# A change to a kernel

A Trainium2 kernel in Tile for eight cores. Each change is traced through the code before it is run; then its result is given, and at the end why.

## The reference

~~~python
import jax, jax.numpy as jnp
from jax import lax
import numpy as np
D_MODEL = 1024
BATCH = 1
SEQ = 512
DEPTH = 2
N_META = 16
BLOCK_Q = 128
N_HEADS_SB = 8
N_HEADS_FOX = 8
HEAD_DIM = D_MODEL // (N_HEADS_SB + N_HEADS_FOX)
D_SB = N_HEADS_SB * HEAD_DIM
D_FOX = N_HEADS_FOX * HEAD_DIM
D_IN_ATTN = 3 * D_SB + 3 * D_FOX + N_HEADS_FOX
D_FF = 2816
POOL_WINDOWS = (2, 4, 8, 16)
N_POOL_GROUPS = len(POOL_WINDOWS)
POOL_GROUP = D_MODEL // N_POOL_GROUPS
RMS_EPS = 1e-6
N_EVEN = (DEPTH + 1) // 2
N_ODD = DEPTH // 2
kernel_name = "hybrid_stickbreak_fox_pool_macaron"
def rms_norm(x, g):
    xf = x.astype(jnp.float32)
    y = xf * lax.rsqrt(jnp.mean(xf * xf, axis=-1, keepdims=True) + RMS_EPS)
    return (y * g.astype(jnp.float32)).astype(x.dtype)
def swiglu(h, w_in, w_out):
    u = h @ w_in
    gate, up = u[..., :D_FF], u[..., D_FF:]
    return (jax.nn.silu(gate) * up) @ w_out
def attn_mixer(h, w_in, b_f, w_out):
    B, L, _ = h.shape
    proj = h @ w_in
    offs = np.cumsum([0, D_SB, D_SB, D_SB, D_FOX, D_FOX, D_FOX])
    def heads(i, n):
        t = proj[..., offs[i]:offs[i + 1]]
        return t.reshape(B, L, n, HEAD_DIM).transpose(0, 2, 1, 3)
    qa, ka, va = heads(0, N_HEADS_SB), heads(1, N_HEADS_SB), heads(2, N_HEADS_SB)
    qb, kb, vb = heads(3, N_HEADS_FOX), heads(4, N_HEADS_FOX), heads(5, N_HEADS_FOX)
    f_logit = proj[..., offs[6]:]
    log_f = jax.nn.log_sigmoid(f_logit.astype(jnp.float32) + b_f.astype(jnp.float32))
    c = jnp.cumsum(log_f, axis=1).transpose(0, 2, 1)
    scale = HEAD_DIM ** -0.5
    starts = [0] + list(range(N_META, L, BLOCK_Q))
    ends = starts[1:] + [L]
    out_sb, out_fox = [], []
    for q0, q1 in zip(starts, ends):
        tpos = jnp.arange(q0, q1)[:, None]
        spos = jnp.arange(q1)[None, :]
        strict = spos < tpos
        causal = spos <= tpos
        z = jnp.einsum('bhqd,bhkd->bhqk', qa[:, :, q0:q1], ka[:, :, :q1]).astype(jnp.float32) * scale
        log_not = jnp.where(strict, jax.nn.log_sigmoid(-z), 0.0)
        rest = lax.cumsum(log_not, axis=3, reverse=True) - log_not
        a_w = jnp.where(strict, jnp.exp(jax.nn.log_sigmoid(z) + rest), 0.0)
        out_sb.append(jnp.einsum('bhqk,bhkd->bhqd', a_w.astype(va.dtype), va[:, :, :q1]))
        s = jnp.einsum('bhqd,bhkd->bhqk', qb[:, :, q0:q1], kb[:, :, :q1]).astype(jnp.float32) * scale
        s = s + c[:, :, q0:q1, None] - c[:, :, None, :q1]
        p = jax.nn.softmax(jnp.where(causal, s, -jnp.inf), axis=-1)
        out_fox.append(jnp.einsum('bhqk,bhkd->bhqd', p.astype(vb.dtype), vb[:, :, :q1]))
    o_sb = jnp.concatenate(out_sb, axis=2).transpose(0, 2, 1, 3).reshape(B, L, D_SB)
    o_fox = jnp.concatenate(out_fox, axis=2).transpose(0, 2, 1, 3).reshape(B, L, D_FOX)
    return jnp.concatenate([o_sb, o_fox], axis=-1) @ w_out
def pool_mixer(h, w_pool, scale):
    B, L, _ = h.shape
    hf = h.astype(jnp.float32).reshape(B, L, N_POOL_GROUPS, POOL_GROUP)
    cs0 = jnp.concatenate([jnp.zeros((B, 1, N_POOL_GROUPS, POOL_GROUP), jnp.float32),
                           jnp.cumsum(hf, axis=1)], axis=1)
    t = jnp.arange(L)
    pooled = []
    for g, w in enumerate(POOL_WINDOWS):
        cg = cs0[:, :, g]
        upper = cg[:, 1:]
        lower = jnp.concatenate([jnp.zeros((B, w - 1, POOL_GROUP), jnp.float32),
                                 cg[:, :L - w + 1]], axis=1)
        cnt = jnp.minimum(t + 1, w).astype(jnp.float32)[None, :, None]
        pooled.append((upper - lower) / cnt - hf[:, :, g])
    p = jnp.stack(pooled, axis=2).astype(h.dtype)
    y = jnp.einsum('blgc,gcd->blgd', p, w_pool).reshape(B, L, D_MODEL)
    return y * scale
def setup_float32(seed: int = 0) -> dict:
    key = jax.random.key(0)
    ks = jax.random.split(key, 20)
    f32 = jnp.float32
    nrm = lambda k, shp, s: jax.random.normal(k, shp, f32) * s
    return {
        "x": nrm(ks[0], (BATCH, SEQ, D_MODEL), 1.0),
        "meta_tokens": nrm(ks[1], (N_META, D_MODEL), 1.0),
        "g_ffn1": 1.0 + nrm(ks[2], (DEPTH, D_MODEL), 0.02),
        "w_ffn1_in": nrm(ks[3], (DEPTH, D_MODEL, 2 * D_FF), D_MODEL ** -0.5),
        "w_ffn1_out": nrm(ks[4], (DEPTH, D_FF, D_MODEL), D_FF ** -0.5),
        "g_mix": 1.0 + nrm(ks[5], (DEPTH, D_MODEL), 0.02),
        "g_ffn2": 1.0 + nrm(ks[6], (DEPTH, D_MODEL), 0.02),
        "w_ffn2_in": nrm(ks[7], (DEPTH, D_MODEL, 2 * D_FF), D_MODEL ** -0.5),
        "w_ffn2_out": nrm(ks[8], (DEPTH, D_FF, D_MODEL), D_FF ** -0.5),
        "w_attn_in": nrm(ks[9], (N_EVEN, D_MODEL, D_IN_ATTN), D_MODEL ** -0.5),
        "b_forget": 2.0 + nrm(ks[10], (N_EVEN, N_HEADS_FOX), 0.1),
        "w_attn_out": nrm(ks[11], (N_EVEN, D_SB + D_FOX, D_MODEL), (D_SB + D_FOX) ** -0.5),
        "w_pool": nrm(ks[12], (N_ODD, N_POOL_GROUPS, POOL_GROUP, POOL_GROUP), POOL_GROUP ** -0.5),
        "pool_scale": 1.0 + nrm(ks[13], (N_ODD, D_MODEL), 0.02),
        "g_final": 1.0 + nrm(ks[14], (D_MODEL,), 0.02),
    }
def reference_float32(x, meta_tokens, g_ffn1, w_ffn1_in, w_ffn1_out, g_mix, g_ffn2,
              w_ffn2_in, w_ffn2_out, w_attn_in, b_forget, w_attn_out,
              w_pool, pool_scale, g_final):
    B = x.shape[0]
    meta = jnp.broadcast_to(meta_tokens[None].astype(x.dtype), (B, N_META, D_MODEL))
    h = jnp.concatenate([meta, x], axis=1)
    for layer in range(DEPTH):
        h = h + 0.5 * swiglu(rms_norm(h, g_ffn1[layer]), w_ffn1_in[layer], w_ffn1_out[layer])
        u = rms_norm(h, g_mix[layer])
        i = layer // 2
        if layer % 2 == 0:
            h = h + attn_mixer(u, w_attn_in[i], b_forget[i], w_attn_out[i])
        else:
            h = h + pool_mixer(u, w_pool[i], pool_scale[i])
        h = h + 0.5 * swiglu(rms_norm(h, g_ffn2[layer]), w_ffn2_in[layer], w_ffn2_out[layer])
    return rms_norm(h, g_final)[:, N_META:]
_drawn_inputs = setup_float32
def setup_float32(seed=0):
    import zlib
    import numpy as np
    out = dict(_drawn_inputs(seed))
    spreads = {}
    factors = {'g_ffn1': 4.646,
     'g_mix': 3.177,
     'g_ffn2': 5.957,
     'b_forget': 49.592,
     'pool_scale': 18.685,
     'g_final': 8.22}
    for name, (base, spread) in spreads.items():
        noise = np.random.default_rng([zlib.crc32(name.encode()), seed]).standard_normal(out[name].shape)
        drawn = base * np.exp(spread * noise) if base else spread * noise
        out[name] = __import__('jax').numpy.asarray(drawn.astype(out[name].dtype))
    for name, factor in factors.items():
        out[name] = (out[name] * factor).astype(out[name].dtype)
    return out
def setup_inputs():
    return {k: jnp.asarray(v).astype(jnp.bfloat16) for k, v in setup_float32(0).items()}
def reference(**inputs):
    out = reference_float32(**{k: v.astype(jnp.float32) for k, v in inputs.items()})
    return jax.tree.map(lambda v: v.astype(jnp.bfloat16), out)
~~~

## The kernel

This version passes the check below. Parts that the changes do not touch are left out, as marked.

~~~python
# ... lines 1 to 3 stand in the diff
ACT = mybir.ActivationFunctionType
ALU = mybir.AluOpType
AX = mybir.AxisListType
BF = mybir.dt.bfloat16
F32 = mybir.dt.float32
TH = 264
OWN = 33
HALO = 15
EXT = OWN + HALO
FF = 352
CH = [(0, 3), (3, 6), (6, 8)]
NEG = -1.0e30
# ... lines 16 to 23 left out
class K:
# ... lines 25 to 27 left out
    def pt(self, shape, dt, name, tag=None):
        if tag is None:
            return self.ph.tile(shape, dt, name=name)
        return self.ph.tile(shape, dt, name=name, tag=tag, bufs=2)
    def phase(self, name):
        return self.tc.tile_pool(name=name, bufs=1, reuse_waits="tile")
    def sb(self, shape, dt, name, tag=None, bufs=None):
        if tag is None:
            return self.one.tile(shape, dt, name=name)
        if shape[-1] in (EXT, 8 * HALO, TH + HALO):
            return self.ph.tile(shape, dt, name=name, tag=tag, bufs=2)
        return self.rot.tile(shape, dt, name=name, tag=tag)
    def ps(self, name, dt=F32, aux=False):
        n = 512 if dt == F32 else 1024
        pool = self.psx if aux else self.psm
        return pool.tile([128, n], dt, name=name, tag="x" if aux else "m")
    def evac(self, out, in_, scale=None):
        nc = self.nc
        self.alt ^= 1
        if self.alt:
            if scale is None:
                nc.scalar.copy(out, in_)
            else:
                nc.scalar.activation(out, in_, ACT.Copy, scale=scale)
        else:
            if scale is None:
                nc.vector.tensor_copy(out, in_)
            else:
                nc.vector.tensor_scalar(out, in_, scale, None, ALU.mult)
# ... lines 57 to 68 stand in the diff
        nc.vector.memset(self.oinv[:], 1.0 / 1024.0)
        self.eps = self.sb([1, 2, EXT], BF, "eps")
        nc.vector.memset(self.eps[:, 0, :], EPS_HI)
        nc.vector.memset(self.eps[:, 1, :], EPS_LO)
        zero = self.sb([128, 128], F32, "zero")
        g = nc.gpsimd
        nc.vector.memset(self.onesf[:], 1.0)
        nc.vector.memset(zero[:], 0.0)
        nc.vector.memset(self.ones[:], 1.0)
        nc.vector.memset(self.mones[:], -1.0)
# ... lines 79 to 87 stand in the diff
        nc, ins = self.nc, self.ins
        self.vt = vt = self.sb([64, 128], BF, "vt")
        self.vnames = ["f10", "f11", "m0", "m1", "f20", "f21", "ps", "fin"]
        for i, n in enumerate(("g_ffn1", "g_mix", "g_ffn2")):
            nc.scalar.dma_start(out=vt[16 * i:16 * i + 16, :], in_=ins[n].rearrange("l (c p) -> (l c) p", p=128))
        nc.scalar.dma_start(out=vt[48:56, :], in_=ins["pool_scale"][0].rearrange("(c p) -> c p", p=128))
        nc.scalar.dma_start(out=vt[56:64, :], in_=ins["g_final"].rearrange("(c p) -> c p", p=128))
    def vectors(self):
        nc = self.nc
        pv = self.ps("pv", BF, aux=True)
        nc.tensor.transpose(pv[:, 0:64], self.vt[:], self.ident[0:64, 0:64])
        gv = self.sb([128, 64], F32, "gv")
        nc.vector.tensor_copy(gv[:], pv[:, 0:64])
        self.g = {n: gv[:, 8 * i:8 * i + 8] for i, n in enumerate(self.vnames)}
    def win_load(self, name, layer, tag, split=8):
        nc = self.nc
        w = self.wp3.tile([128, 8, 704], BF, name=tag, tag="wi")
        src = self.ins[name][layer].rearrange("(c p) (t f) -> p c t f", p=128, t=2)
        step = 8 // split
        out = []
        def piece(c):
            def go():
                nc.sync.dma_start(out=w[:, c, :].rearrange("p (t f) -> p t f", t=2), in_=src[:, c, :, bass.ds(self.pid * FF, FF)])
            return w[0:1, c, 0:1], go
        return w, [piece(c) for c in range(8)]
    def wout_load(self, name, layer, tag):
        nc = self.nc
        w = self.wp3.tile([128, 3, 1024], BF, name=tag, tag="wo")
        src = self.ins[name][layer]
        def piece(m):
            n = min(128, FF - 128 * m)
            def go():
                nc.sync.dma_start(out=w[0:n, m, :], in_=src[128 * m:128 * m + n])
            return w[0:1, m, 0:1], go
        return w, [piece(m) for m in range(3)]
    def pump(self, n=1):
        for _ in range(n):
            if self.loads:
                touch, go = self.loads.pop(0)
                self.nc.vector.memset(touch, 0.0)
                go()
    def start(self):
# ... lines 130 to 134 left out
        nc.sync.dma_start(out=e[16:32], in_=x[bass.ds(((self.pid + 7) & 7) * OWN + 17, 16)])
        nc.sync.dma_start(out=e[32:49], in_=x[bass.ds(self.pid * OWN, 17)])
        nc.sync.dma_start(out=self.own[1][:], in_=x[bass.ds(self.pid * OWN + 248, OWN)])
    def selector(self):
        nc = self.nc
        si = self.sb([49, OWN], mybir.dt.int32, "si")
        nc.gpsimd.iota(si[:], [[-1, OWN]], base=0, channel_multiplier=1)
# ... lines 142 to 144 left out
        nc.gpsimd.iota(pi[:], [[1, 8]], base=0, channel_multiplier=0)
# ... lines 146 to 148 left out
        nc.vector.tensor_copy(self.pf[:], pq[:, bass.ds(self.pidv, 1)])
        off = self.sb([128, 1], F32, "off")
# ... lines 151 to 157 left out
        self.sel = self.sb([49, OWN], BF, "sel")
# ... lines 159 to 170 left out
        for _ in range(n):
# ... lines 172 to 178 left out
        for _ in range(2):
# ... lines 180 to 194 left out
    def ffn(self, key, rhs, w, wo, ext=None, tanh=False):
        nc = self.nc
        lo = 0 if ext is None else HALO
        act = self.sb([128, 3, TH + lo], BF, f"act{key}", tag=f"act{lo}")
        if ext == 0:
            nc.gpsimd.memset(act[:, :, 0:HALO], 0.0)
        elif ext == 1:
            nc.gpsimd.tensor_copy(act[0:96, :, 0:HALO], self.act0[0:96, :, TH:TH + HALO])
            nc.gpsimd.tensor_copy(act[96:128, 0:2, 0:HALO], self.act0[96:128, 0:2, TH:TH + HALO])
        self.act0 = act
        for m in range(3):
            n = min(128, FF - 128 * m)
            gp, up = self.ps(f"g{key}{m}"), self.ps(f"u{key}{m}")
            for dst, off in ((gp, 0), (up, FF)):
                for c in range(8):
                    o = off + 128 * m
                    nc.tensor.matmul(dst[0:n, 0:TH], w[:, c, o:o + n], rhs(c), start=c == 0, stop=c == 7)
                if off == 0:
                    yield
            self.glu(key, act[:, :, lo:TH + lo], m, gp, up, tanh)
            yield
        w_ = OWN + lo
        self.P[key] = P = [self.sb([128, 8, 4, w_], BF, f"P{key}{k}", tag=f"P{k}{w_}") for k in range(2)]
        for f in range(8):
            op = self.ps(f"o{key}{f}")
            for m in range(3):
                n = min(128, FF - 128 * m)
                nc.tensor.matmul(op[:, 0:TH + lo], wo[0:n, m, 128 * f:128 * f + 128], act[0:n, m, :], start=m == 0, stop=m == 2)
            a = op[:, 0:TH + lo]
            src = bass.AP(a.tensor, a.offset, [a.ap[0], [OWN, 8], [1, w_]])
            self.evac(P[f // 4][:, :, f % 4, :], src, 0.25 if tanh else 0.5)
            if f == 3:
                self.Q[key] = [self.reduce(key + "0", P[0], w_)]
            if f == 7:
                self.Q[key].append(self.reduce(key + "1", P[1], w_))
            yield
    def reduce(self, key, P, n):
        q = self.sb([128, 4 * n], BF, f"q{key}", tag=f"q{key[-1]}{n}")
        src = P[:].rearrange("p s c j -> p s (c j)")
        with self.tc.collective(replica_groups=G8, shared_outs=[q[:]], shared_ins=[P[:]], sems=1) as cc:
            (recv,) = cc.sems
            inc = cc.remote_dma_broadcast_einops(q[:], src, remote_sem=recv, reduce="R p S f -> S p f", op=ALU.add)
            cc.wait_inc(recv, inc, acquire=[q[:]], acquire_for_writing=[P[:]])
        return q[:].rearrange("p (c j) -> p c j", j=n)
    def mean_start(self, key, n):
        nc = self.nc
        sp = self.ps(f"ssp{key}", aux=True)
        for e in range(2):
            nc.tensor.matmul(sp[:, 0:n], self.ones[0:1, :], self.eps[0:1, e, 0:n], start=e == 0, stop=False, skip_group_check=True)
        return sp
    def absorb(self, key, h, Q, g, lo):
        nc = self.nc
        n = EXT - lo
        sq = self.sb([128, 8, n], BF, f"sq{key}", tag=f"sq{n}")
        hg = self.sb([128, 8, n], F32, f"hg{key}", tag=f"hg{n}")
        for k in range(2):
            c = slice(4 * k, 4 * k + 4)
            if Q is not None:
                nc.vector.tensor_tensor(h[:, c, lo:EXT], h[:, c, lo:EXT], Q[k], ALU.add)
            nc.scalar.activation(sq[:, c], h[:, c, lo:EXT], ACT.Square)
        nc.vector.tensor_tensor(hg[:], h[:, :, lo:EXT], g.unsqueeze(2).to_broadcast([128, 8, n]), ALU.mult)
        return sq, hg
    def normed(self, key, sq, hg, out):
        nc = self.nc
        n = sq.shape[2]
        sp = self.mean_start(key, n)
        for c in range(8):
            nc.tensor.matmul(sp[:, 0:n], self.oinv[:], sq[:, c, :], start=False, stop=c == 7, skip_group_check=True)
        rs = self.rstd(key, n, sp[:, 0:n])
        nc.vector.tensor_tensor(out, hg[:], rs[:].unsqueeze(1).to_broadcast([128, 8, n]), ALU.mult)
    def norm(self, key, h, g, lo, out):
        sq, hg = self.absorb(key, h, None, g, lo)
        self.normed(key, sq, hg, out)
    def gather(self, key, mine, n, tag="hn"):
        e = self.sb([128, 8, n], BF, f"e{key}", tag=f"{tag}{n}")
        with self.tc.collective(replica_groups=G8, shared_outs=[e[:]], sems=1) as cc:
            (recv,) = cc.sems
            inc = cc.remote_dma_broadcast_einops(e[:], mine, remote_sem=recv, repeat="R p f -> S p R f")
            cc.wait_inc(recv, inc, acquire=[e[:]])
        return e
    def norm_gather(self, key, h, g, pre=None, halo=False):
        nc = self.nc
        n = 8 * OWN
        sq, hg = pre or self.absorb(key, h, None, g, HALO)
        mine = self.sb([128, n], BF, f"mine{key}", tag="mine")
        self.normed(key, sq, hg, mine[:].rearrange("p (c j) -> p c j", j=OWN))
        e = self.gather(key, mine[:], n)
        if halo:
            hm = self.sb([128, 8 * HALO], BF, f"hm{key}", tag="hm")
            nc.vector.tensor_copy(hm[:].rearrange("p (c j) -> p c j", j=HALO), h[:, :, EXT - HALO:EXT])
            self.es[key[-1]] = self.gather("h" + key, hm[:], 8 * HALO, tag="eh")
        return e[:].rearrange("p r (c j) -> p r c j", j=OWN)
    def upd(self, h, q, lo):
        self.nc.vector.tensor_tensor(h[:, :, lo:EXT], h[:, :, lo:EXT], q, ALU.add)
# ... lines 289 to 309 stand in the diff
    def attn_bias(self):
        nc = self.nc
        self.bfb = self.sb([128, 1], BF, "bfb")
# ... lines 313 to 478 stand in the diff
        with self.tc.collective(replica_groups=G8, shared_outs=[ob[:]], sems=1) as cc:
            (recv,) = cc.sems
            inc = cc.remote_dma_broadcast_einops(ob[:], self.oT[h][:].rearrange("p (s j) -> p s j", j=OWN), remote_sem=recv, rearrange="R p S f -> S p R f")
            cc.wait_inc(recv, inc, acquire=[ob[:]])
        self.ob[h] = ob
    def oproj(self, h):
        nc = self.nc
        ob = self.ob[h]
        p = self.ps(f"op{h}")
        for f in range(8):
            for r in range(8):
                nc.tensor.matmul(p[:, OWN * f:OWN * f + OWN], self.wo[:, r, 128 * f:128 * f + 128], ob[:, r, :], start=r == 0, stop=r == 7)
        self.upd(self.h[h], p[:, 0:TH].rearrange("p (c j) -> p c j", j=OWN), HALO)
# ... lines 492 to 497 left out
    def pool_setup(self):
# ... lines 499 to 501 left out
        nc.gpsimd.iota(ti[:], [[1, OWN]], base=1, channel_multiplier=0)
        nc.vector.tensor_copy(t1[:], ti[:])
        pf = self.sb([128, 1], F32, "pf33")
        nc.vector.tensor_scalar(pf[:], self.pf[:], float(OWN), None, ALU.mult)
        nc.vector.tensor_scalar(t1[:], t1[:], pf[:], None, ALU.add)
        self.rc = [self.sb([128, 8, OWN], F32, f"rc{h}") for h in range(2)]
        for g in range(4):
            w = float(2 << g)
            for k in range(2):
                nc.vector.tensor_scalar(self.rc[0][:, 2 * g + k, :], t1[:], w, None, ALU.min)
            nc.vector.memset(self.rc[1][:, 2 * g:2 * g + 2, :], 1.0 / w)
        nc.vector.reciprocal(self.rc[0][:], self.rc[0][:])
    def pool_bufs(self):
        nc = self.nc
        self.hz = self.pt([128, 2, 9, 8 * HALO], BF, "hz")
        nc.vector.memset(self.h[0][:, :, 0:HALO], 0.0)
        nc.gpsimd.memset(self.hz[:, 0, 0, :], 0.0)
    def halo_res(self, h, e):
# ... lines 520 to 524 left out
        nc.vector.tensor_copy(self.h[h][:, :, 0:HALO], z[:, h, bass.ds(self.pidv, 1), :].rearrange("p o (c j) -> p (o c) j", j=HALO))
    def pool(self, h, pre):
        nc = self.nc
        u = self.pt([128, 8, EXT], F32, f"u{h}", tag="u")
        self.normed(f"pl{h}", pre[0], pre[1], u[:])
        s2 = self.pt([128, 8, EXT], F32, f"s2{h}", tag="s2")
        s4 = self.pt([128, 6, EXT], F32, f"s4{h}", tag="s4")
        s8 = self.pt([128, 4, EXT], F32, f"s8{h}", tag="s8")
        s16 = self.pt([128, 2, EXT], F32, f"s16{h}", tag="s16")
        def add(o, i, sh):
            lo = 2 * sh - 1
            nc.vector.tensor_tensor(o[:, :, lo:EXT], i[:, :, lo:EXT], i[:, :, lo - sh:EXT - sh], ALU.add)
        add(s2, u[:], 1)
        add(s4, s2[:, 2:8], 2)
        add(s8, s4[:, 2:6], 4)
        add(s16, s8[:, 2:4], 8)
        pm = self.pt([128, 8, OWN], F32, f"pm{h}", tag="pm")
        for g, s in enumerate((s2, s4, s8, s16)):
            nc.vector.tensor_tensor(pm[:, 2 * g:2 * g + 2], s[:, 0:2, HALO:EXT], self.rc[h][:, 2 * g:2 * g + 2], ALU.mult)
        pb = self.pt([128, 8, OWN], BF, f"pb{h}", tag="pb")
        nc.vector.tensor_tensor(pb[:], pm[:], u[:, :, HALO:EXT], ALU.subtract)
        p = self.ps(f"py{h}")
        for c in range(8):
            g, mo = c // 2, c % 2
            for k in range(2):
                nc.tensor.matmul(p[:, OWN * c:OWN * c + OWN], self.wp[:, g, k, 128 * mo:128 * mo + 128], pb[:, 2 * g + k, :], start=k == 0, stop=k == 1)
        y = self.pt([128, 8, OWN], F32, f"y{h}", tag="y")
        nc.vector.tensor_tensor(y[:], p[:, 0:TH].rearrange("p (c j) -> p c j", j=OWN), self.g["ps"].unsqueeze(2).to_broadcast([128, 8, OWN]), ALU.mult)
        self.upd(self.h[h], y[:], HALO)
    def final(self, h, pre):
        nc = self.nc
        fo = self.sb([128, 8, OWN], BF, f"fo{h}")
        self.normed(f"fin{h}", pre[0], pre[1], fo[:])
        p = self.ps(f"fp{h}", BF, aux=True)
        for c in range(8):
            nc.tensor.transpose(p[0:OWN, 128 * c:128 * c + 128], fo[:, c, :], self.ident[:])
        ft = self.sb([OWN, 1024], BF, f"ft{h}")
        self.evac(ft[:], p[0:OWN, :])
        e = self.pt([OWN, 8, 1024], BF, f"fe{h}")
        with self.tc.collective(replica_groups=G8, shared_outs=[e[:]], sems=1) as cc:
            (recv,) = cc.sems
            inc = cc.remote_dma_broadcast_einops(e[:], ft[:], remote_sem=recv, repeat="R p f -> S p R f")
            cc.wait_inc(recv, inc, acquire=[e[:]])
# ... lines 568 to 573 left out
    def post(self, key, h, g, halo=False, ext=False):
        lo = 0 if ext else HALO
        pre = self.absorb(key, self.h[h], self.Q[key], self.g["m1" if ext else g], lo)
        yield
        if ext:
            self.pool(h, pre)
            yield
# ... lines 581 to 593 stand in the diff
        hn = self.hn[h]
        return lambda c: hn[:, :, c, :]
    def run(self):
        nc, tc = self.nc, self.tc
        E = mybir.EngineType
        self.pid = nc.sync.partition_id()
        self.pidv = nc.vector.partition_id()
        self.qT, self.kT, self.v, self.fl, self.nl, self.cb = {}, {}, {}, {}, {}, {}
        self.hn0, self.hn, self.es, self.P, self.Q, self.ob = {}, {}, {}, {}, {}, {}
        with tc.manual_schedule(engines={E.PE, E.SP, E.Activation, E.DVE, E.Pool}):
# ... lines 604 to 610 stand in the diff
        for _, go in p1i:
            go()
        self.load_vectors()
        self.consts()
        self.selector()
        self.attn_bias()
        self.vectors()
        w1o, p1o = self.wout_load("w_ffn1_out", 0, "w1o")
        w2i, p2i = self.win_load("w_ffn2_in", 0, "w2i")
        w2o, p2o = self.wout_load("w_ffn2_out", 0, "w2o")
        w3i, p3i = self.win_load("w_ffn1_in", 1, "w3i")
        w3o, p3o = self.wout_load("w_ffn1_out", 1, "w3o")
        self.loads = p1o + self.attn_weights() + p2i + p2o + self.attn_wo() + p3i + p3o + self.pool_w()
        self.oT = [self.sb([128, TH], BF, f"oT{h}") for h in range(2)]
        self.own_res(0)
        self.hn[0] = self.norm_gather("fa", self.h[0], self.g["f10"])
# ... lines 627 to 660 stand in the diff
            self.halo_res(1, self.es["1"])
            xa = self.post("d0", 0, "f21", ext=True)
            self.weave(self.ffn("d1", self.rhs(1), w3i, w3o, ext=1), xa, {4: 1, 5: 1, 9: 1}, NP)
            xb = self.post("d1", 1, "f21", ext=True)
            self.weave(self.ffn("e0", self.rhs(0), w4i, w4o), xb, {4: 1, 5: 1, 9: 1}, NP)
        with self.phase("ph3") as self.ph:
            step = 0
            for _ in self.ffn("e1", self.rhs(1), w4i, w4o):
                step += 1
                if step == 4:
                    pre = self.absorb("e0", self.h[0], self.Q["e0"], self.g["fin"], HALO)
                if step == 5:
                    self.final(0, pre)
            pre = self.absorb("e1", self.h[1], self.Q["e1"], self.g["fin"], HALO)
            self.final(1, pre)
# ... lines 676 to 681 left out
~~~

## The check

Each version is built for the chip and then run in the instruction-level simulator with its race detector on. The run must end, and the outputs must be finite and agree with the reference within bounds. A version can fail by a data race, a semaphore race, a deadlock, NaN or inf, wrong values, a read of memory that it has not written, or a refusal by the build. The simulator fills memory that was never written with NaN and refuses most reads of bytes that still belong to an earlier tile. Tile gives a tile its slot at its first write; tiles of one tag take their slots in the order in which the code first writes them, while other ready work may be reordered; a deadlock over slots is found when the kernel is built.

## Change 1, to the kernel above

~~~diff
--- before.py
+++ after.py
@@ -1,3 +1,4 @@
+import itertools
 from concourse import mybir
 import concourse.bass as bass
 G8 = [list(range(8))]
@@ -57,12 +58,12 @@
     def consts(self):
         nc = self.nc
         self.ident = self.sb([128, 128], BF, "ident")
-        self.identf = self.sb([128, 128], F32, "identf")
         self.ones = self.sb([128, 128], BF, "ones")
         self.onesf = self.sb([128, 128], F32, "onesf")
         self.mones = self.sb([128, 128], BF, "mones")
         self.mtri = self.sb([128, 128], BF, "mtri")
-        self.trif = self.sb([128, 128], F32, "trif")
+        self.nm_fxT = self.sb([128, 128], BF, "nm_fxT")
+        self.tb = self.sb([1, 1], F32, "tb")
         self.nm_sb = self.sb([128, 128], BF, "nm_sb")
         self.nm_fx = self.sb([128, 128], BF, "nm_fx")
         self.oinv = self.sb([128, 128], BF, "oinv")
@@ -79,9 +80,8 @@
         def sel(out, in_, fill, mult, step, op, base=0):
             g.affine_select(out[:], in_[:], [[step, 128]], op, fill, base=base, channel_multiplier=mult)
         sel(self.ident, zero, 1.0, 1, -1, ALU.not_equal)
-        sel(self.identf, zero, 1.0, 1, -1, ALU.not_equal)
         sel(self.mtri, self.mones, 0.0, 1, -1, ALU.is_ge)
-        sel(self.trif, self.onesf, 0.0, -1, 1, ALU.is_ge)
+        sel(self.nm_fxT, zero, NEG, -1, 1, ALU.is_ge)
         sel(self.nm_sb, zero, NEG, -1, 1, ALU.is_gt)
         sel(self.nm_fx, zero, NEG, 1, -1, ALU.is_ge)
     def load_vectors(self):
@@ -289,21 +289,24 @@
     def attn_weights(self):
         nc = self.nc
         src = self.ins["w_attn_in"][0].rearrange("(c p) f -> p c f", p=128)
-        self.wa = wa = self.sb([128, 8, 385], BF, "wa")
-        def piece(k, b, n, m):
+        self.wa = wa = self.sb([128, 8, 384], BF, "wa")
+        self.wf = wf = self.sb([128, 8, 64], BF, "wf")
+        self.wf1 = wf1 = self.sb([128, 8, 1], BF, "wf1")
+        def piece(k, b):
             def go():
-                nc.sync.dma_start(out=wa[:, :, k:k + n], in_=src[:, :, bass.ds(self.pid * m + b, n)])
+                nc.sync.dma_start(out=wa[:, :, k:k + 64], in_=src[:, :, bass.ds(self.pid * 64 + b, 64)])
             return wa[0:1, 0, k:k + 1], go
-        out = [piece(64 * k, b, 64, 64) for k, b in enumerate((0, 1536, 512, 2048, 1024, 2560))]
-        out.append(piece(384, 3072, 1, 1))
-        return out
+        def fgo():
+            nc.sync.dma_start(out=wf1[:], in_=src[:, :, bass.ds(self.pid + 3072, 1)])
+        nc.gpsimd.memset(wf[:], 0.0)
+        return [(wf1[0:1, 0, 0:1], fgo)] + [piece(64 * k, b) for k, b in enumerate((1536, 0, 2048, 512, 2560, 1024))]
     def attn_wo(self):
         nc = self.nc
         self.wo = wo = self.sb([128, 8, 1024], BF, "wo")
         so = self.ins["w_attn_out"][0]
         def piece(k, r):
             def go():
-                a = 512 * k + 64 * r
+                a = 512 * (1 - k) + 64 * r
                 nc.sync.dma_start(out=wo[64 * k:64 * k + 64, r:r + 2], in_=so[a:a + 128].rearrange("(r p) f -> p r f", p=64))
             return wo[64 * k:64 * k + 1, r, 0:1], go
         return [piece(k, r) for k in range(2) for r in range(0, 8, 2)]
@@ -313,166 +316,162 @@
         nc.sync.dma_start(out=self.bfb[:], in_=self.ins["b_forget"][0:1, bass.ds(self.pid, 1)].to_broadcast([128, 1]))
     def attn_setup(self):
         nc = self.nc
-        self.bf = self.sb([128, 1], F32, "bf")
-        nc.vector.tensor_copy(self.bf[:], self.bfb[:])
-        self.valid = self.sb([128, 3], F32, "valid")
-        nc.vector.memset(self.valid[:], 1.0)
-        nc.gpsimd.affine_select(self.valid[:, 2:3], self.valid[:, 2:3], [[0, 1]], ALU.is_gt, 0.0, base=66, channel_multiplier=-1)
-    def qkv(self, h, hn):
+        self.nb = self.sb([128, 1], F32, "nb")
+        nc.vector.tensor_scalar(self.nb[:], self.bfb[:], -1.0, None, ALU.mult)
+        for k in (0, 32):
+            nc.vector.tensor_copy(self.wf[:, :, k:k + 1], self.wf1[:])
+    def attn_bufs(self):
+        nc = self.nc
+        self.qb, self.kb, self.qs, self.ks, self.vf, self.vs, self.C = [], [], [], [], [], [], []
+        for h in range(2):
+            for lst, nm in ((self.qb, "qb"), (self.kb, "kb"), (self.qs, "qs"), (self.ks, "ks")):
+                lst.append(self.sb([128, TH], BF, f"{nm}{h}"))
+            self.vf.append(self.sb([128, 3, 128], BF, f"vf{h}"))
+            self.vs.append(self.sb([128, 3, 64], BF, f"vs{h}"))
+            self.C.append(self.sb([128, TH], F32, f"C{h}"))
+            g = nc.gpsimd
+            g.memset(self.qb[h][64:128], 0.0)
+            g.memset(self.qb[h][64:65], 1.0)
+            g.memset(self.qb[h][96:97], 1.0)
+            g.memset(self.vf[h][:, :, 64:128], 1.0)
+        self.vT = [self.sb([128, 297], BF, f"vT{h}") for h in range(2)]
+        for h in range(2):
+            nc.gpsimd.memset(self.vT[h][:, TH:297], 0.0)
+        self.onr = self.sb([128, TH], F32, "onr")
+        nc.gpsimd.memset(self.onr[:], 1.0)
+    def table(self, func):
+        self.nc.scalar.activation(self.tb[:], self.onesf[0:1, 0:1], func)
+    def attn(self, hq, hn):
         nc, wa = self.nc, self.wa
-        out = []
-        for k in range(2):
-            p = self.ps(f"qk{h}{k}")
+        qb, kb, qs, ks = self.qb[hq], self.kb[hq], self.qs[hq], self.ks[hq]
+        act, dve, pe = nc.scalar, nc.vector, nc.tensor
+        def proj(k):
+            p = self.ps(f"qk{hq}{k}")
             for c in range(8):
-                nc.tensor.matmul(p[:, 0:TH], wa[:, c, 128 * k:128 * k + 128], hn[:, :, c, :], start=c == 0, stop=c == 7)
-            t = self.pt([128, TH], BF, f"qkT{h}{k}")
-            self.evac(t[:], p[:, 0:TH], 0.125 if k == 0 else None)
-            out.append(t)
-        hc = self.pt([128, 8, TH], BF, f"hc{h}")
-        for lo, eng in ((0, nc.vector), (5, nc.gpsimd)):
-            hi = 5 if lo == 0 else 8
-            eng.tensor_copy(hc[:, lo:hi, :].rearrange("p c (r j) -> p c r j", j=OWN), hn[:, :, lo:hi, :].rearrange("p r c j -> p c r j"))
-        v = self.pt([128, 3, 128], BF, f"v{h}")
-        fl = self.pt([128, 3], F32, f"fl{h}")
-        nc.vector.memset(fl[:], 0.0)
+                pe.matmul(p[:, 0:TH], wa[:, c, 128 * k:128 * k + 128], hn[:, :, c, :], start=c == 0, stop=c == 7)
+            return p
+        p = proj(0)
+        act.activation(qs[64:128], p[64:128, 0:TH], ACT.Copy, scale=0.125)
+        dve.tensor_scalar(qb[0:64], p[0:64, 0:TH], 0.125, None, ALU.mult)
+        p = proj(1)
+        act.copy(ks[64:128], p[64:128, 0:TH])
+        dve.tensor_copy(kb[0:64], p[0:64, 0:TH])
+        p = self.ps(f"f{hq}", aux=True)
+        for c in range(8):
+            pe.matmul(p[64:128, 0:TH], self.wf[:, c, :], hn[:, :, c, :], start=c == 0, stop=c == 7)
+        nl = self.pt([128, TH], F32, f"nl{hq}")
+        act.activation(nl[64:128], p[64:128, 0:TH], ACT.Softplus, bias=self.nb[64:128], scale=-1.0)
+        init = self.C[0][64:128, TH - 1:TH] if hq else 0.0
+        dve.tensor_tensor_scan(self.C[hq][64:128], self.onr[64:128], nl[64:128], init, ALU.mult, ALU.add)
+        dve.tensor_copy(kb[64:128], self.C[hq][64:128])
+        dve.tensor_tensor(kb[96:128], self.C[hq][96:128], kb[96:128], ALU.subtract)
+        dg = [(hq, i, a * OWN, (b - a) * OWN) for i, (a, b) in enumerate(CH)]
+        blocks = ([(0, i, a * OWN, (b - a) * OWN) for i, (a, b) in enumerate(CH)] if hq else []) + dg
+        nch = len(blocks)
+        zd = self.ps(f"zd{hq}")
+        zs, sps = [], []
+        off = 0
+        for hk, i, s0, n in blocks:
+            if hk == hq:
+                t0, W = s0, TH - s0
+                zp = zd[:, off:off + W]
+                off += W
+            else:
+                t0, W = 0, TH
+                zp = self.ps(f"z{hq}{i}")[:, 0:TH]
+            zs.append((zp, t0, W))
+        order = list(range(nch))
+        for x in order:
+            hk, i, s0, n = blocks[x]
+            zp, t0, W = zs[x]
+            pe.matmul(zp[0:n], self.ks[hk][64:128, s0:s0 + n], qs[64:128, t0:TH], start=hk != hq or i == 0, stop=False, skip_group_check=True)
+            if hk == hq:
+                pe.matmul(zp[0:n, 0:n], self.ident[0:n, 0:n], self.nm_sb[0:n, 0:n], start=False, stop=False, skip_group_check=True)
+            sp = self.pt([128, TH], BF, f"sp{hq}{x}")
+            act.activation(sp[0:n, t0:TH], zp[0:n], ACT.Softplus)
+            sps.append(sp)
+        self.table(ACT.Exp)
+        yield
+        vT = self.vT[hq]
+        p = proj(2)
+        act.copy(vT[:, 0:TH], p[:, 0:TH])
+        tp = self.ps(f"tp{hq}", BF, aux=True)
+        for i in range(3):
+            pe.transpose(tp[0:99, 128 * i:128 * i + 128], vT[:, 99 * i:99 * i + 99], self.ident[:])
+        tv = tp[0:99, 0:384].rearrange("p (i d) -> p i d", i=3)
+        dve.tensor_copy(self.vf[hq][0:99, :, 0:64], tv[:, :, 0:64])
+        act.copy(self.vs[hq][0:99], tv[:, :, 64:128])
+        yield
+        mx = self.pt([128, 2, 3], BF, f"mx{hq}")
         for i, (a, b) in enumerate(CH):
-            n = (b - a) * OWN
-            p = self.ps(f"v{h}{i}")
-            for c in range(8):
-                nc.tensor.matmul(p[0:n, 0:129], hc[:, c, a * OWN:b * OWN], wa[:, c, 256:385], start=c == 0, stop=c == 7)
-            self.evac(v[0:n, i, :], p[0:n, 0:128])
-            nc.vector.tensor_scalar(fl[0:n, i:i + 1], p[0:n, 128:129], self.bf[0:n], None, ALU.add)
-        self.qT[h], self.kT[h], self.v[h], self.fl[h] = out[0], out[1], v, fl
-    def forget_act(self, h):
-        nc = self.nc
-        nl = self.pt([128, 3], F32, f"nl{h}")
-        nc.scalar.activation(nl[:], self.fl[h][:], ACT.Softplus, scale=-1.0)
-        nc.vector.tensor_tensor(nl[:], nl[:], self.valid[:], ALU.mult)
-        self.nl[h] = nl
-    def forget(self, h):
-        nc = self.nc
-        nl = self.nl[h]
-        p = self.ps(f"fc{h}", aux=True)
-        steps = [(self.trif, nl[0:99, 0:3], 0, 3), (self.onesf, nl[0:99, 0:2], 1, 3), (self.onesf, nl[0:99, 0:1], 2, 3)]
-        if h:
-            tot = self.pt([128, 3], F32, "totA")
-            nc.vector.tensor_reduce(tot[:, 0:1], self.nl[0][:], AX.X, ALU.add)
-            nc.vector.tensor_copy(tot[:, 1:2], tot[:, 0:1])
-            nc.vector.tensor_copy(tot[:, 2:3], tot[:, 0:1])
-            steps.append((self.onesf, tot[0:99, 0:3], 0, 3))
-        for k, (l, r, a, b) in enumerate(steps):
-            nc.tensor.matmul(p[0:99, a:b], l[0:99, 0:99], r, start=k == 0, stop=k == len(steps) - 1, skip_group_check=True)
-        cc = self.pt([128, 3], F32, f"cc{h}")
-        nc.vector.tensor_copy(cc[0:99], p[0:99, 0:3])
-        pb = self.ps(f"fb{h}", aux=True)
-        for i, (a, b) in enumerate(CH):
-            n = (b - a) * OWN
-            dg = self.pt([128, 99], F32, f"dgf{h}{i}", tag="dgf")
-            nc.vector.tensor_scalar(dg[0:n, 0:n], self.identf[0:n, 0:n], cc[0:n, i:i + 1], None, ALU.mult)
-            nc.tensor.matmul(pb[0:99, a * OWN:b * OWN], self.onesf[0:n, 0:99], dg[0:n, 0:n], start=True, stop=True, skip_group_check=True)
-        cb = self.pt([128, TH], F32, f"cb{h}")
-        nc.vector.tensor_copy(cb[0:99], pb[0:99, 0:TH])
-        self.cb[h] = cb
-    def attn(self, hq, hn):
-        nc = self.nc
-        self.qkv(hq, hn)
-        yield
-        self.forget_act(hq)
-        chunks = [(hk, i, a * OWN, (b - a) * OWN) for hk in range(hq + 1) for i, (a, b) in enumerate(CH)]
-        nch = len(chunks)
-        sps = {}
-        def zmm(tag, hk, i, s0, n, last):
-            t0 = s0 if hk == hq else 0
-            p = self.ps(f"{tag}{hq}{hk}{i}")
-            W = TH - t0
-            nc.tensor.matmul(p[0:n, 0:W], self.kT[hk][0:64, s0:s0 + n], self.qT[hq][0:64, t0:TH], start=True, stop=hk != hq and last, skip_group_check=True)
-            if hk == hq:
-                nc.tensor.matmul(p[0:n, 0:n], self.ident[0:n, 0:n], self.nm_sb[0:n, 0:n], start=False, stop=last, skip_group_check=True)
-            return p, t0, W
-        for hk, i, s0, n in chunks:
-            p, t0, W = zmm("z", hk, i, s0, n, True)
-            sp = self.pt([128, TH], BF, f"sp{hq}{hk}{i}")
-            nc.scalar.activation(sp[0:n, t0:TH], p[0:n, 0:W], ACT.Softplus)
-            sps[(hk, i)] = sp
-            if i == 2:
-                yield
-        self.forget(hq)
-        pT = self.pt([128, 6, TH], BF, f"pT{hq}")
-        fx = []
-        av = []
-        def stick2(x):
-            hk, i, s0, n = chunks[x]
-            p, t0, W = zmm("y", hk, i, s0, n, False)
-            nc.tensor.matmul(p[0:n, 0:W], self.mtri[0:n, 0:n], sps[(hk, i)][0:n, t0:TH], start=False, stop=x == nch - 1, skip_group_check=True)
-            for y in range(x + 1, nch):
-                hk2, i2, s2, n2 = chunks[y]
-                u0 = s2 if hk2 == hq else 0
-                nc.tensor.matmul(p[0:n, u0 - t0:W], self.mones[0:n2, 0:n], sps[(hk2, i2)][0:n2, u0:TH], start=False, stop=y == nch - 1, skip_group_check=True)
-            a = self.pt([128, TH], BF, f"aw{hq}{hk}{i}")
-            nc.scalar.activation(a[0:n, t0:TH], p[0:n, 0:W], ACT.Exp)
-            av.append((hk, i, n, t0, a))
-        def fox1(i):
-            a, b = CH[i]
             t0, n = a * OWN, (b - a) * OWN
-            sc = self.pt([128, 2 * TH], F32, f"sc{hq}{i}", tag="sc")
-            mx = self.pt([128, 2], F32, f"mx{hq}{i}")
-            tot = 0
             for hk in range(hq + 1):
                 W = t0 + n if hk == hq else TH
-                p = self.ps(f"s{hq}{i}{hk}")
-                nc.tensor.matmul(p[0:n, 0:W], self.qT[hq][64:128, t0:t0 + n], self.kT[hk][64:128, 0:W], start=True, stop=hk != hq, skip_group_check=True)
+                p = self.ps(f"s{hq}{i}{hk}", aux=hk == hq)
+                pe.matmul(p[0:n, 0:W], qb[:, t0:t0 + n], self.kb[hk][:, 0:W], start=True, stop=hk != hq, skip_group_check=True)
                 if hk == hq:
-                    nc.tensor.matmul(p[0:n, t0:t0 + n], self.ident[0:n, 0:n], self.nm_fx[0:n, 0:n], start=False, stop=True, skip_group_check=True)
-                nc.vector.tensor_tensor(sc[0:n, TH * hk:TH * hk + W], p[0:n, 0:W], self.cb[hk][0:n, 0:W], ALU.add)
-                tot = TH * hk + W
-            nc.vector.tensor_reduce(mx[0:n, 0:1], sc[0:n, 0:tot], AX.X, ALU.max, negate=True)
-            pr = self.pt([128, 2 * TH], BF, f"pr{hq}{i}")
-            nc.scalar.activation(pr[0:n, 0:tot], sc[0:n, 0:tot], ACT.Exp, bias=mx[0:n, 0:1], accum_out=mx[0:n, 1:2])
-            fx.append((i, t0, n, mx, pr))
-        def fox2(i):
-            _, t0, n, mx, pr = fx[i]
-            nc.vector.reciprocal(mx[0:n, 0:1], mx[0:n, 1:2])
-            dg = self.pt([128, 99], BF, f"dg{hq}{i}", tag="dg")
-            nc.vector.tensor_scalar(dg[0:n, 0:n], self.ident[0:n, 0:n], mx[0:n, 0:1], None, ALU.mult)
-            for hk in range(hq + 1):
-                pp = self.ps(f"pp{hq}{i}{hk}")
-                nk = i + 1 if hk == hq else 3
-                for j in range(nk):
-                    a2, b2 = CH[j]
-                    n2 = (b2 - a2) * OWN
-                    s0 = TH * hk + a2 * OWN
-                    nc.tensor.matmul(pp[0:n2, 100 * j:100 * j + n], pr[0:n, s0:s0 + n2], dg[0:n, 0:n], start=True, stop=True, skip_group_check=True)
-                full = min(nk, 2)
-                self.evac(pT[0:99, 3 * hk:3 * hk + full, t0:t0 + n], pp[0:99, 0:100 * full].rearrange("p (k j) -> p k j", j=100)[:, :, 0:n])
-                if nk == 3:
-                    self.evac(pT[0:66, 3 * hk + 2, t0:t0 + n], pp[0:66, 200:200 + n])
-        yield
-        fox1(0)
-        stick2(0)
-        yield
-        fox1(1)
-        stick2(1)
-        yield
-        fox1(2)
-        stick2(2)
-        yield
-        for x in range(3, nch):
-            stick2(x)
-            fox2(x - 3)
-            yield
-        if nch == 3:
-            for x in range(3):
-                fox2(x)
-            yield
+                    pe.matmul(p[0:n, t0:t0 + n], self.ident[0:n, 0:n], self.nm_fx[0:n, 0:n], start=False, stop=True, skip_group_check=True)
+                dve.tensor_reduce(mx[0:n, hk, i:i + 1], p[0:n, 0:W], AX.X, ALU.max, negate=True)
+            if hq:
+                dve.tensor_tensor(mx[0:n, 0, i:i + 1], mx[0:n, 0, i:i + 1], mx[0:n, 1, i:i + 1], ALU.min)
+        yield
+        aw = []
+        for x in range(nch):
+            hk, i, s0, n = blocks[x]
+            zp, t0, W = zs[x]
+            pe.matmul(zp[0:n], self.mtri[0:n, 0:n], sps[x][0:n, t0:TH], start=False, stop=x == nch - 1, skip_group_check=True)
+            for y in range(x + 1, nch):
+                hk2, i2, s2, n2 = blocks[y]
+                u0 = s2 if hk2 == hq else 0
+                pe.matmul(zp[0:n, u0 - t0:W], self.mones[0:n2, 0:n], sps[y][0:n2, u0:TH], start=False, stop=y == nch - 1, skip_group_check=True)
+            a = self.pt([128, TH], BF, f"aw{hq}{x}")
+            act.activation(a[0:n, t0:TH], zp[0:n], ACT.Exp)
+            aw.append(a)
+            if x == 2 and hq:
+                yield
+        yield
+        p = self.ps(f"mr{hq}", aux=True)
+        for i, (a, b) in enumerate(CH):
+            t0, n = a * OWN, (b - a) * OWN
+            pe.matmul(p[0:1, t0:t0 + n], mx[0:n, 0, i:i + 1], self.ident[0:n, 0:n], start=True, stop=True, skip_group_check=True)
+        mr = self.pt([1, TH], BF, f"mr{hq}")
+        dve.tensor_copy(mr[:], p[0:1, 0:TH])
+        fp = []
+        for x in range(nch):
+            hk, i, s0, n = blocks[x]
+            t0 = s0 if hk == hq else 0
+            W = TH - t0
+            p = self.ps(f"e{hq}{x}")
+            pe.matmul(p[0:n, 0:W], self.kb[hk][:, s0:s0 + n], qb[:, t0:TH], start=True, stop=False, skip_group_check=True)
+            if hk == hq:
+                pe.matmul(p[0:n, 0:n], self.ident[0:n, 0:n], self.nm_fxT[0:n, 0:n], start=False, stop=False, skip_group_check=True)
+            pe.matmul(p[0:n, 0:W], self.ones[0:1, 0:n], mr[:, t0:TH], start=False, stop=True, skip_group_check=True)
+            a = self.pt([128, TH], BF, f"fp{hq}{x}")
+            act.activation(a[0:n, t0:TH], p[0:n, 0:W], ACT.Exp)
+            fp.append(a)
+        yield
         o = self.ps(f"osb{hq}", aux=True)
-        for x, (hk, i, n, t0, a) in enumerate(av):
-            nc.tensor.matmul(o[0:64, t0:TH], self.v[hk][0:n, i, 0:64], a[0:n, t0:TH], start=x == 0, stop=x == nch - 1, skip_group_check=True)
-        nc.scalar.copy(self.oT[hq][0:64], o[0:64, 0:TH])
+        for x in range(nch):
+            hk, i, s0, n = blocks[x]
+            t0 = s0 if hk == hq else 0
+            pe.matmul(o[64:128, t0:TH], self.vs[hk][0:n, i, :], aw[x][0:n, t0:TH], start=x == 0, stop=x == nch - 1, skip_group_check=True)
+        act.copy(self.oT[hq][64:128], o[64:128, 0:TH])
         o = self.ps(f"ofx{hq}", aux=True)
-        ch = [(hk, i, (b - a) * OWN, a * OWN if hk == hq else 0) for hk in range(hq + 1) for i, (a, b) in enumerate(CH)]
-        for x, (hk, i, n, t0) in enumerate(ch):
-            nc.tensor.matmul(o[64:128, t0:TH], self.v[hk][0:n, i, 64:128], pT[0:n, 3 * hk + i, t0:TH], start=x == 0, stop=x == nch - 1, skip_group_check=True)
-        nc.vector.tensor_copy(self.oT[hq][64:128], o[64:128, 0:TH])
+        for x in range(nch):
+            hk, i, s0, n = blocks[x]
+            t0 = s0 if hk == hq else 0
+            pe.matmul(o[:, t0:TH], self.vf[hk][0:n, i, :], fp[x][0:n, t0:TH], start=x == 0, stop=x == nch - 1, skip_group_check=True)
+        rc = self.pt([64, TH], F32, f"rcp{hq}")
+        dve.reciprocal(rc[:], o[64:128, 0:TH])
+        dve.tensor_tensor(self.oT[hq][0:64], o[0:64, 0:TH], rc[:], ALU.mult)
+        self.o_exchange(hq)
+        yield
+    def attn_out(self, h, g):
+        self.oproj(h)
+        pre = self.absorb(f"b{h}", self.h[h], None, self.g[g], HALO)
+        yield
+        self.hn[h] = self.norm_gather(f"b{h}", self.h[h], self.g[g], pre=pre)
+        yield
     def o_exchange(self, h):
         nc = self.nc
         ob = self.sb([128, 8, OWN], BF, f"ob{h}")
@@ -581,13 +580,15 @@
             pre = None
         self.hn[h] = self.norm_gather(g + key, self.h[h], self.g[g], pre=pre, halo=halo)
         yield
-    def weave(self, main, side, plan, pump={}):
+    def weave(self, main, side, plan, pump={}, do={}):
         step = 0
         for _ in main:
             step += 1
             for _ in range(plan.get(step, 0)):
                 next(side, None)
             self.pump(pump.get(step, 0))
+            if step in do:
+                do[step]()
         for _ in side:
             pass
     def rhs(self, h):
@@ -604,7 +605,7 @@
             self.body()
     def body(self):
         nc, tc = self.nc, self.tc
-        NP = {8: 1, 9: 1, 10: 1, 11: 1, 12: 1, 13: 1}
+        NP = {3: 2, 4: 2, 5: 2}
         self.h = []
         self.start()
         w1i, p1i = self.win_load("w_ffn1_in", 0, "w1i")
@@ -627,34 +628,33 @@
         self.pump(3)
         self.own_res(1)
         self.hn[1] = self.norm_gather("fb", self.h[1], self.g["f10"])
-        self.weave(self.ffn("a0", self.rhs(0), w1i, w1o), iter(()), {}, {2: 2, 3: 1, 4: 1, 5: 1, 6: 1, 7: 1, 8: 1, 9: 1, 10: 1, 11: 1, 12: 1, 13: 1})
+        self.attn_bufs()
+        self.weave(self.ffn("a0", self.rhs(0), w1i, w1o), iter(()), {}, {1: 4, 2: 3, 3: 2, 4: 2, 5: 2, 6: 2, 7: 1, 8: 1, 9: 1})
         self.attn_setup()
         xa = self.post("a0", 0, "m0")
-        self.weave(self.ffn("a1", self.rhs(1), w1i, w1o), xa, {4: 1, 5: 1}, NP)
+        self.weave(self.ffn("a1", self.rhs(1), w1i, w1o), xa, {4: 1, 5: 1}, {3: 2, 4: 2, 5: 2}, {6: lambda: self.table(ACT.Softplus)})
         w4i, p4i = self.win_load("w_ffn2_in", 1, "w4i")
         w4o, p4o = self.wout_load("w_ffn2_out", 1, "w4o")
         self.loads += p4i + p4o
         with self.phase("ph1") as self.ph:
             xb = self.post("a1", 1, "m0")
-            self.weave(self.attn(0, self.hn[0]), xb, {2: 1, 3: 1}, {3: 2, 4: 2, 5: 2})
-            self.o_exchange(0)
+            self.weave(self.attn(0, self.hn[0]), xb, {2: 1, 3: 1}, {4: 2})
             self.pool_setup()
+            self.table(ACT.Softplus)
             at = self.attn(1, self.hn[1])
+            oa = self.attn_out(0, "f20")
+            next(at)
+            next(oa)
+            next(oa)
             next(at)
             next(at)
-            self.pump(4)
-            self.oproj(0)
-            self.hn[0] = self.norm_gather("b0", self.h[0], self.g["f20"])
             next(at)
-            next(at)
-            self.weave(self.ffn("c0", self.rhs(0), w2i, w2o, tanh=True), at, {1: 1, 2: 1, 3: 1, 4: 1, 5: 1, 6: 2}, NP)
-            self.o_exchange(1)
+            side = itertools.chain(at, self.attn_out(1, "f20"))
+            self.weave(self.ffn("c0", self.rhs(0), w2i, w2o, tanh=True), side, {1: 1, 2: 1, 3: 1, 5: 1, 6: 1}, {1: 2, 2: 2, 3: 2, 4: 2})
         with self.phase("ph2") as self.ph:
             self.pool_bufs()
             xa = self.post("c0", 0, "f11", halo=True)
-            self.oproj(1)
-            self.hn[1] = self.norm_gather("b1", self.h[1], self.g["f20"])
-            self.weave(self.ffn("c1", self.rhs(1), w2i, w2o), xa, {1: 1, 2: 1}, NP)
+            self.weave(self.ffn("c1", self.rhs(1), w2i, w2o), xa, {4: 1, 5: 1}, NP)
             self.halo_res(0, self.es["0"])
             xb = self.post("c1", 1, "f11", halo=True)
             self.weave(self.ffn("d0", self.rhs(0), w3i, w3o, ext=0), xb, {4: 1, 5: 1}, NP)
~~~

### Trace

Step 1. The hunks in order.
- `itertools` is imported.
- `consts`: `identf` and `trif` go; `nm_fxT` and `tb` come.
- `attn_weights`: `wa` shrinks to 384 columns in a new head order; `wf`, `wf1` are new.
- `attn_wo`: the two row halves swap.
- `attn_setup` makes `nb` and fills two columns of `wf`; `attn_bufs` makes persistent q/k/v/C buffers; `table` writes `tb`.
- `attn` is rewritten: z stays in PSUM, and fox is computed transposed with a ones block in `vf`. `attn_out` is new.
- `weave` gets `do`; pump plans and the attention steps in `body` move.

Step 2. Head order. Pieces land at columns 0, 64, 128, ... from bases 1536, 0, 2048, 512, 2560, 1024. In the reference these are fox q, sb q, fox k, sb k, fox v, sb v. So `proj(k)` gives fox on partitions 0:64 and sb on 64:128. `attn` writes sb to `oT[hq][64:128]` and fox to `[0:64]`. `a = 512 * (1 - k) + 64 * r` puts fox rows (512 and up) at k = 0. These agree.

Step 3. Are the weights loaded before they are read? `pump(3)` takes `p1o`. The a0 plan sums to 4+3+2+2+2+2+1+1+1 = 18, and the list holds 7 + 8 + 3 = 18: `wf1`, `wa`, w2i and w2o are complete before `attn_setup` reads `wf1`. The a1 plan takes 6 pieces of `wo`; `{4: 2}` in attention 0, which has six yields, takes the last two. `oproj(0)` follows. c1 takes 6: w3o's three and the next three, from `pool_w` on.

Step 4. `pool_w`'s length is not printed. With four pieces, w4i begins at the 42nd load, in d0, after c1 has read w2i. By the end of d1 52 loads are issued, and 48 + 4 are needed. With two pieces or fewer, a w4i piece would be pumped at c1 step 5, before c1's last read of w2i at step 6; with two `wi` slots its vector memset could then wait behind that read. The printed lines settle neither the length nor the slots, so this remains a possibility without proof.

Step 5. Forget path. `wf` is zeroed, then columns 0 and 32 receive `wf1`, so `p[64:128]` has the logit on partitions 64 and 96 and zero elsewhere. `nl[64:128]` is softplus(-f - b). The scan over `onr` = 1 forms state*1 + nl, and half 1 starts from `C[0][64:128, TH - 1:TH]`, written during attention 0. That is -c of the reference. `kb[64:128]` is its bf16 rounding, and `kb[96:128]` becomes C minus that rounding. `qb` is 0 on 64:128 except 1.0 on partitions 64 and 96, so a K=128 product adds high part plus residual. The unused rows are finite times zero. All SBUF operands of the residual subtract start at 96, and those of the scan at 64.

Step 6. PSUM bank `zd`. Widths are 264, 165 and 66, total 495 of 512 columns. Block i = 0 uses `start=True` with n = 99, covering all four quadrants; its clear comes first. Blocks 1 and 2 use `start=False` on disjoint columns whose bits are clear, so they overwrite. The Trainium skill's PSUM page names this as a working idiom. The mask and later `mtri`, `mones` products find set bits and add. Softplus reads between; a synchronised read in mid-group is allowed there, and Tile orders accesses to one bank.

Step 7. Stick sum for half 1. Block x = 0 has t0 = 0; y = 1, 2 have u0 = 0, and y = 3, 4, 5 have u0 = 0, 99, 198, into columns `u0 - t0:W`. For x = 4, t0 = 99 and y = 5 gives 99:165. For x = 5 only `mtri` runs, with stop. Every `sps[y]` range read starts at that block's t0, so it was written. Each exponent is z minus the suffix of softplus, as in the reference.

Step 8. PSUM slots. In half 1, z10, z11, z12 and zd1 stay live from the first `next(at)`. Then op0, qk12 and s1i0 take tag m one after another, so five m slots are needed at least. Slots come from a free pool, not a fixed rotation, so z10 staying live does not block a later tile while another is free. By the fourth `next(at)` the three z tiles are gone, leaving zd1 beside gp of c0. The bank counts stand in omitted lines; fewer than five would deadlock the build. At most two aux tiles are wanted together.

Step 9. Fox softmax. `nm_fx` keeps p - j >= 0 with queries on partitions; `nm_fxT` keeps j - p >= 0 with keys on partitions. Both are causal. `mx` holds the negated max; `ALU.min` joins the halves properly. The product with `ident` lays it out as row `mr`, and `ones[0:1, 0:n]` adds it to each key row. Its bf16 rounding enters numerator and denominator alike. The denominator comes from columns 64:128 of `vf`, memset to 1.0. `rc` and `o[0:64]` start on partition 0; the final multiply has one PSUM input. Is a bf16 result of a max reduce refused? It accumulates nothing, though the Trainium skill does not say what the builder checks.

Step 10. `vT[:, TH:297]` is zeroed, so the third transpose reads 198:297 all written. Transposes write even runs of 128 bf16 at aligned starts. `tv` covers 0:99 x 384, all written.

Step 11. Order of generators. Half 1 yields after z, v, max, aw 0-2, aw 3-5, fp and output. Four `next(at)` calls leave it after aw 2. c0 steps 1, 2, 3 finish aw, fp and output with the exchange; step 5 exhausts `at` and enters `attn_out(1)`; step 6 gathers. `hn[1]` serves proj(2) after the b0 gather; by then m0a0 is no longer read, so two hn slots suffice. `self.hn[1]` is set before c1. `attn_out(0)` comes after `o_exchange(0)`, inside attention 0.

Step 12. Space. The persistent pool grows by about 12 KB, while ph1 loses `hc`, `pr`, `pT`, `sc` and `cb`, about 20 KB. The total cannot be formed; growth in ph2 is modest. The PSUM tile and the SBUF tile both named `mr{hq}` lie in different pools, and names repeated in loops are usual in Tile.

Step 13. Weighing. No printed line gives a wrong value, an unwritten read or an illegal operand. Remaining risks are PSUM slots (step 8), the load count (step 4) and a builder check on `mx`. The riskiest new access is accumulating into `zd` after softplus has read it; `start=hk != hq or i == 0` closes it. The forecast is a pass.

Verdict before the run: it passes the check (chance of passing: 77 in 100).

### Result

The version passed the check.

## Why change 1 passed

A near version gave wrong values:

~~~text
AssertionError: relative error 9.187836e-01 > 2e-2
assert 0.9187836011550428 < 0.02
~~~

From that version to this one:

~~~diff
--- before.py
+++ after.py
@@ -385,5 +385,5 @@
             hk, i, s0, n = blocks[x]
             zp, t0, W = zs[x]
-            pe.matmul(zp[0:n], self.ks[hk][64:128, s0:s0 + n], qs[64:128, t0:TH], start=True, stop=False, skip_group_check=True)
+            pe.matmul(zp[0:n], self.ks[hk][64:128, s0:s0 + n], qs[64:128, t0:TH], start=hk != hq or i == 0, stop=False, skip_group_check=True)
             if hk == hq:
                 pe.matmul(zp[0:n, 0:n], self.ident[0:n, 0:n], self.nm_sb[0:n, 0:n], start=False, stop=False, skip_group_check=True)
~~~

The place most easily broken is the shared bank `zd`. The three diagonal blocks, 264 + 165 + 66 = 495 columns, are opened one after another, but their `mtri` and `mones` products are added only three yields later in half 0 and four in half 1, after the v and max sections. The PSUM page decides the case: a starting matmul clears the written-bits of the whole 2 KiB bank in every quadrant it touches, and a later non-starting matmul overwrites where the bit is clear. `start=hk != hq or i == 0` starts `zd` once, with n = 99, so all four quadrants are covered. Blocks 1 and 2 find clear bits on their own columns and overwrite, which sets those bits, so every later product adds.

In the near version `start=True` on block 1 clears block 0's bits in all four quadrants. Block 2 (n = 66) clears block 1's on partitions 0 to 95. The data stay, so softplus still reads the right z. The later `mtri` product then replaces z and the `nm_sb` mask there instead of adding to them, and `Exp` yields finite but wrong weights, unmasked ones included. That fits `relative error 9.187836e-01` without NaN. Only this line differs, so the run pins it. The off-diagonal blocks have banks of their own and need `start=True`.

On a chip. No chip run of this version is shown, and a pass in the simulator leaves that open.

The trace in hindsight. The forecast was right. Step 6 decided it, and step 13 named the same line. Step 12 is false in "about 20 KB": `hc` 8,448, `pr` 6,336, `pT` 6,336, `sc` 4,224 and `cb` 2,112 bytes make 27,456 per partition. Its "about 12 KB" of persistent growth is about 11.1 KB net, once `identf`, `trif` and the narrower `wa` are taken off. Steps 4, 8, 11 and 12 rested on left-out lines: the length of `pool_w`, the `wi`, PSUM and `hn` slot counts, and the other tiles. The pass settles that these suffice and that the builder accepts the bf16 `mx` of step 9.

To carry over. When several accumulation groups are packed into the same quadrants of one PSUM bank and finished later, check that in each bank and quadrant only the first matmul starts (or, on trn2, that the region is memset to 0 and none starts), and that the groups keep to disjoint columns.
